# A change to a kernel

A Trainium2 kernel in Tile for eight cores. Each change is traced through the code before it is run; then its result is given, and at the end why.

## The inputs

From the reference program:

~~~python
D_MODEL = 2048
BATCH = 1
SEQ = 256
DEPTH = 1
MIX_W = D_MODEL // 2
DIFF_HEADS = 8
DIFF_HEAD_DIM = MIX_W // DIFF_HEADS // 2
DIFF_V_DIM = 2 * DIFF_HEAD_DIM
CONV_CH = MIX_W
CONV_WIDTH = 31
RET_HEADS = 8
RET_HEAD_DIM = MIX_W // RET_HEADS
N_BRANCH = 3
XATTN_HEADS = 4
XATTN_HEAD_DIM = D_MODEL // XATTN_HEADS
MEM_TOKENS = 256
FFN_HIDDEN = -(-8 * D_MODEL // (3 * 256)) * 256
ROPE_THETA = 10000.0
Q_BLOCK = 128
RET_CHUNK = 128
EPS = 1e-6
NEG_INF = -1e30
IN_SPLITS = [MIX_W, MIX_W, MIX_W,
             2 * CONV_CH,
             MIX_W, MIX_W, MIX_W, MIX_W,
             N_BRANCH * D_MODEL]
IN_COLS = sum(IN_SPLITS)
kernel_name = "hybrid_diffattn_conformer_retention_block"
_drawn_inputs = setup_float32
def setup_float32(seed: int = 0) -> dict:
    key = jax.random.key(0)
    ks = jax.random.split(key, 24)
    f32 = jnp.float32
    def nrm(k, shape, fan_in):
        return jax.random.normal(k, shape, f32) * fan_in ** -0.5
    def gain(k, shape):
        return 1.0 + 0.02 * jax.random.normal(k, shape, f32)
    return {
        "x": jax.random.normal(ks[0], (BATCH, SEQ, D_MODEL), f32),
        "mem": jax.random.normal(ks[1], (BATCH, MEM_TOKENS, D_MODEL), f32),
        "norm_mix": gain(ks[2], (DEPTH, D_MODEL)),
        "w_in": nrm(ks[3], (DEPTH, D_MODEL, IN_COLS), D_MODEL),
        "diff_lambda": 0.1 * jax.random.normal(ks[4], (DEPTH, 4, DIFF_HEAD_DIM), f32),
        "diff_subln": gain(ks[5], (DEPTH, DIFF_V_DIM)),
        "conv_w": nrm(ks[6], (DEPTH, CONV_WIDTH, CONV_CH), CONV_WIDTH),
        "conv_b": 0.02 * jax.random.normal(ks[7], (DEPTH, CONV_CH), f32),
        "conv_ln_g": gain(ks[8], (DEPTH, CONV_CH)),
        "conv_ln_b": 0.02 * jax.random.normal(ks[9], (DEPTH, CONV_CH), f32),
        "ret_gn_g": gain(ks[10], (DEPTH, MIX_W)),
        "w_branch": nrm(ks[11], (DEPTH, N_BRANCH, MIX_W, D_MODEL), MIX_W),
        "w_out": nrm(ks[12], (DEPTH, D_MODEL, D_MODEL), D_MODEL),
        "norm_xattn": gain(ks[13], (DEPTH, D_MODEL)),
        "norm_mem": gain(ks[14], (DEPTH, D_MODEL)),
        "xattn_wq": nrm(ks[15], (DEPTH, D_MODEL, D_MODEL), D_MODEL),
        "xattn_wkv": nrm(ks[16], (DEPTH, D_MODEL, 2 * D_MODEL), D_MODEL),
        "xattn_wo": nrm(ks[17], (DEPTH, D_MODEL, D_MODEL), D_MODEL),
        "norm_ffn": gain(ks[18], (DEPTH, D_MODEL)),
        "ffn_w13": nrm(ks[19], (DEPTH, D_MODEL, 2 * FFN_HIDDEN), D_MODEL),
        "ffn_w2": nrm(ks[20], (DEPTH, FFN_HIDDEN, D_MODEL), FFN_HIDDEN),
        "norm_final": gain(ks[21], (D_MODEL,)),
    }
def setup_float32(seed=0):
    import zlib
    import numpy as np
    out = dict(_drawn_inputs(seed))
    spreads = {}
    factors = {'norm_mix': 2.689,
     'diff_lambda': 8.0,
     'diff_subln': 5.912,
     'conv_b': 4.267,
     'conv_ln_g': 8.0,
     'conv_ln_b': 8.0,
     'ret_gn_g': 8.0,
     'norm_xattn': 8.0,
     'norm_mem': 8.0,
     'norm_ffn': 12.021,
     'norm_final': 7.615}
    for name, (base, spread) in spreads.items():
        noise = np.random.default_rng([zlib.crc32(name.encode()), seed]).standard_normal(out[name].shape)
        drawn = base * np.exp(spread * noise) if base else spread * noise
        out[name] = __import__('jax').numpy.asarray(drawn.astype(out[name].dtype))
    for name, factor in factors.items():
        out[name] = (out[name] * factor).astype(out[name].dtype)
    return out
def setup_inputs():
    return {k: jnp.asarray(v).astype(jnp.bfloat16) for k, v in setup_float32(0).items()}
~~~

## The kernel

This version passes the check below. Parts that the changes do not touch are left out, as marked.

~~~python
import math
import numpy as np
import ml_dtypes
import concourse.bass as bass
import concourse.tile as tile
from concourse import mybir
from concourse.replica_groups import get_cc_xor_peer_info
BF = mybir.dt.bfloat16
HF = mybir.dt.float16
F32 = mybir.dt.float32
ALU = mybir.AluOpType
ACTF = mybir.ActivationFunctionType
AX = mybir.AxisListType
GROUPS = [list(range(8))]
CORES = ("core_a", "core_b", "hbm")
EPS = 1e-6
HID = 704
def input_shard_spec():
    return {
        "conv_w": (None, None, CORES),
        "conv_b": (None, CORES),
        "conv_ln_g": (None, CORES),
# ... lines 23 to 32 left out
def _tables():
    def bf(a):
        return np.asarray(a, np.float32).astype(ml_dtypes.bfloat16)
    ident = np.eye(128, dtype=np.float32)
    def rot(half, blocks):
        p = np.zeros((128, 128), np.float32)
        size = 2 * half
        for b in range(blocks):
            for i in range(half):
                p[b * size + i + half, b * size + i] = -1.0
                p[b * size + i, b * size + i + half] = 1.0
        return p
    mask = np.where(np.arange(128)[None, :] <= np.arange(128)[:, None], 0.0, -1e30)
    t = np.arange(256, dtype=np.float32)
# ... lines 47 to 63 left out
    dec *= 128 ** -0.5
    return bf(ident), packed, trig, dec.reshape(1024, 256).astype(np.float16)
def kernel(tc, ins, outs):
    nc = tc.nc
# ... lines 68 to 79 left out
    OFF = {'wca': 0, 'wcb': 4096, 'wrq': 8192, 'wrk': 12288, 'wtk': 16384, 'wdq': 28672, 'wdk': 32768, 'wg0': 36864, 'wg1': 45056, 'wg2': 53248, 'w13': 0, 'aa0': 45056, 'wkv': 61440, 'wo': 61440, 'gfin': 69632, 'aT0': 73728, 'aT1': 75264, 'wb': 77824, 'aa1': 77824, 'xt': 90112, 'memt': 90112, 'x1a0': 90112, 'x1a1': 94336, 'diag': 98560, 'mT': 98560, 'oa0': 98560, 'oa1': 102656, 'xT': 106752, 'o0': 106752, 'o1': 110848, 'wq': 114944, 'wout': 131328, 'w2': 114944, 'x_junk': 139520, 'm_junk': 151808, 'yall': 139520, 'x2a0': 139520, 'x2a1': 143744, 'mga0': 151808, 'mga1': 156032, 'cst': 151808, 'csta': 153856, 'fa0': 151808, 'fa1': 156032, 'tabs': 77824, 'packed': 164352, 'x10': 164352, 'x11': 165376, 'mgd0': 166400, 'rgs': 167168, 'yc': 168192, 'u': 169216, 'rq_o': 169792, 'rk_o': 170304, 'dq_o': 170816, 'dk_o': 171328, 'x20': 167168, 'x21': 168192, 'x2h0': 169216, 'x2h1': 169728, 'x2l0': 170240, 'x2l1': 170752, 'oT0': 171264, 'x1p0': 57344, 'x1p1': 57888, 'x2p0': 58432, 'x2p1': 58976, 'fp0': 59520, 'fp1': 60064, 'fact0': 90112, 'fth00': 98560, 'fth01': 99968, 'fact1': 94336, 'fth10': 101376, 'fth11': 102784, 'cmu': 155904, 'xn': 114944, 'mn': 0, 'kh': 160256, 'vh': 162304, 'wsrc': 151808}
    from contextlib import ExitStack
    with ExitStack() as st:
        P_ = st.enter_context(tc.tile_pool(name="main", bufs=1))
        BIG = st.enter_context(tc.tile_pool(name="big", bufs=1))
        class P:
            @staticmethod
            def tile(shape, dtype, name):
                if name in OFF:
                    return BIG.tile(shape, dtype, name=name, offset=OFF[name])
                return P_.tile(shape, dtype, name=name)
        st.enter_context(tc.manual_schedule(engines={mybir.EngineType.PE, mybir.EngineType.Pool}))
        WK = st.enter_context(tc.tile_pool(name="wk", bufs=2))
        nhalf = P.tile([128, 4], F32, name="nhalf")
        nc.gpsimd.memset(nhalf[:], -0.5)
        def rsq(dst, src):
            nc.gpsimd.tensor_tensor(dst, src, nhalf[0:src.shape[0], 0:src.shape[1]], op=ALU.pow)
        PS = st.enter_context(tc.tile_pool(name="ps", bufs=1, space=bass.MemoryType.PSUM))
        def psA(shape, name, dtype=F32):
            return PS.tile(shape, dtype, name=name, tag="A", bufs=4)
        def psB(shape, name, dtype=F32):
            return PS.tile(shape, dtype, name=name, tag="B", bufs=2)
        def psC(shape, name, dtype=F32):
            return PS.tile(shape, dtype, name=name, tag="C", bufs=2)
        loads = []
        depth = [3]
        def load(dst, src):
            d = nc.sync.dma_start(out=dst, in_=src)
            if len(loads) >= depth[0]:
                tc.add_manual_dep(
                    d.ins, loads[-depth[0]].ins.name,
                    mybir.DependencyInfo(mybir.DependencyClass.Sync, mybir.DependencyReason.DATA),
                    reason="pace",
                )
            loads.append(d)
            return d
        xt = P.tile([128, 2, 2048], BF, name="xt")
        for t in range(2):
            load(xt[:, t, :], x[0, t * 128:(t + 1) * 128, :])
        ident = P.tile([128, 128], BF, name="ident")
        nc.scalar.dma_start(out=ident[:], in_=ident_d[:, :])
        gv = P.tile([32, 128], BF, name="gv")
        nc.scalar.dma_start(out=gv[0:16, :], in_=ins["norm_mix"][0, :].rearrange("(k p) -> k p", p=128))
        nc.scalar.dma_start(out=gv[16:32, :], in_=ins["norm_mem"][0, :].rearrange("(k p) -> k p", p=128))
        def colload(dst, col0, width, halves=2):
            ks = 16 // halves
            for hh in range(halves):
                load(
                    dst[:, hh * ks:(hh + 1) * ks, :],
                    w_in[0, hh * ks * 128:(hh + 1) * ks * 128, bass.ds(pid * width + col0, width)]
                    .rearrange("(k p) c -> p k c", p=128),
                )
        wca = P.tile([128, 16, 128], BF, name="wca"); colload(wca[:], 3072, 128)
        wcb = P.tile([128, 16, 128], BF, name="wcb"); colload(wcb[:], 4096, 128)
        wg = []
        def gload(b):
            w_ = P.tile([128, 16, 256], BF, name=f"wg{b}")
            colload(w_[:], 9216 + b * 2048, 256)
            wg.append(w_)
        gload(0)
        sv = P.tile([40, 128], BF, name="sv")
# ... lines 141 to 148 left out
        packed = P.tile([128, 384], BF, name="packed")
        nc.sync.dma_start(out=packed[:], in_=packed_d[:, :])
        rotd, rotr, mask = packed[:, 0:128], packed[:, 128:256], packed[:, 256:384]
        wrq = P.tile([128, 16, 128], BF, name="wrq"); colload(wrq[:], 5120, 128)
        tabs = P.tile([128, 4, 256], HF, name="tabs")
        nc.sync.dma_start(out=tabs[:].rearrange("p a b -> p (a b)"), in_=trig_d[:, :])
        wrk = P.tile([128, 16, 128], BF, name="wrk"); colload(wrk[:], 6144, 128)
        dec = P.tile([128, 256], HF, name="dec")
        nc.sync.dma_start(out=dec[:], in_=dec_d[bass.ds(pid * 128, 128), :])
        dl = P.tile([128, 4, 64], BF, name="dl")
# ... lines 159 to 163 left out
        wtk = P.tile([128, 16, 384], BF, name="wtk")
        colload(wtk[:, :, 0:128], 7168, 128)
        colload(wtk[:, :, 128:256], 8192, 128)
        colload(wtk[:, :, 256:384], 2048, 128)
        wdq = P.tile([128, 16, 128], BF, name="wdq"); colload(wdq[:], 0, 128)
        wdk = P.tile([128, 16, 128], BF, name="wdk"); colload(wdk[:], 1024, 128)
        def rms_norm(src, name, dve_tiles=0):
            ss = P.tile([128, 2], F32, name=f"{name}_ss")
            rc = P.tile([128, 2], F32, name=f"{name}_rc")
            s2 = P.tile([128, 2], F32, name=f"{name}_s2")
            junk = P.tile([128, 2048], BF, name=f"{name}_junk")
            sn = P.tile([128, 2, 2048], HF, name=f"{name}n")
            for t in range(2):
                if t < dve_tiles:
                    nc.scalar.activation(junk[:, 0:1024], src[:, t, 0:1024], ACTF.Square, scale=2048 ** -0.5, accum_out=ss[:, t:t + 1])
                    nc.vector.scalar_tensor_tensor(junk[:, 1024:2048], in0=src[:, t, 1024:2048], scalar=1.0 / 2048, in1=src[:, t, 1024:2048],
                                                   op0=ALU.mult, op1=ALU.mult, accum_out=s2[:, t:t + 1])
                    nc.vector.tensor_scalar(rc[:, t:t + 1], ss[:, t:t + 1], s2[:, t:t + 1], EPS, op0=ALU.add, op1=ALU.add)
                else:
                    nc.scalar.activation(junk[:], src[:, t, :], ACTF.Square, scale=2048 ** -0.5, accum_out=ss[:, t:t + 1])
                    nc.vector.tensor_scalar(rc[:, t:t + 1], ss[:, t:t + 1], EPS, None, op0=ALU.add)
                rsq(rc[:, t:t + 1], rc[:, t:t + 1])
                nc.vector.tensor_scalar(sn[:, t, :], src[:, t, :], rc[:, t:t + 1], None, op0=ALU.mult)
            return sn, rc
        def rms_T(sn, gsl, name):
            sT = P.tile([128, 16, 256], HF, name=f"{name}T")
            for g4 in range(4):
                p = psA([128, 4, 256], f"{name}_tp{g4}", HF)
                for t in range(2):
                    for kk in range(4):
                        k = g4 * 4 + kk
                        nc.tensor.transpose(p[:, kk, t * 128:(t + 1) * 128], sn[:, t, k * 128:(k + 1) * 128], ident16[:])
                if g4 % 2 == 0:
                    nc.vector.tensor_tensor(
                        sT[:, g4 * 4:g4 * 4 + 4, :], p[:],
                        gcol[:, gsl + g4 * 4:gsl + g4 * 4 + 4].unsqueeze(2).broadcast_to([128, 4, 256]), op=ALU.mult)
                else:
                    for kk in range(4):
                        k = g4 * 4 + kk
                        nc.scalar.activation(sT[:, k, :], p[:, kk, :], ACTF.Copy, scale=gcol[:, gsl + k:gsl + k + 1])
            return sT
        ident16 = P.tile([128, 128], HF, name="ident16")
        nc.gpsimd.tensor_copy(ident16[:], ident[:])
        wsrc = P.tile([128, 256], HF, name="wsrc")
        nc.vector.memset(wsrc[:], 0.0)
        def warm(n, name):
            p = psC([128, 256], name)
            for i in range(n):
                nc.tensor.matmul(p[:], lhsT=wsrc[:, 0:128], rhs=wsrc[:], start=True, stop=True)
        warm(40, "warm0")
        xn, rx = rms_norm(xt, "x", 1)
        gcol = P.tile([128, 32], F32, name="gcol")
        pt = psC([128, 32], "pt_g", BF)
        nc.tensor.transpose(pt[:], gv[:], ident[0:32, 0:32])
        nc.vector.tensor_copy(gcol[:], pt[:])
        xT = rms_T(xn, 0, "x")
        gload(2)
        memt = P.tile([128, 2, 2048], BF, name="memt")
        for t in range(2):
            load(memt[:, t, :], mem[0, t * 128:(t + 1) * 128, :])
        xs = P.tile([128, 2, 256], BF, name="xs")
        load(xs[:], x[0, :, bass.ds(pid * 256, 256)].rearrange("(t p) c -> p t c", p=128))
        wkv = P.tile([128, 16, 512], BF, name="wkv")
# ... lines 227 to 229 left out
        wb = P.tile([128, 3, 8, 256], BF, name="wb")
        for b in range(3):
            load(wb[:, b], ins["w_branch"][0, b, :, :].rearrange("(k p) c -> p k c", p=128))
        def kload(dst, src, pieces=2):
            ks = 16 // pieces
            for hh in range(pieces):
                load(dst[:, hh * ks:(hh + 1) * ks, :],
                     src[hh * ks * 128:(hh + 1) * ks * 128, :].rearrange("(k p) c -> p k c", p=128))
        wout = P.tile([128, 16, 256], BF, name="wout"); kload(wout[:], ins["w_out"][0, :, :])
        wq = P.tile([128, 16, 512], BF, name="wq"); kload(wq[:], ins["xattn_wq"][0, :, :], 4)
        class Exchange:
            def __init__(self, outs, stream):
                self.ctx = tc.collective(replica_groups=GROUPS, shared_outs=outs, sems=len(outs), stream=stream)
                self.cc = self.ctx.__enter__()
            def gather(self, i, dst, src):
                inc = self.cc.remote_dma_broadcast_einops(dst, src, remote_sem=self.cc.sems[i], repeat="R p f -> S p R f")
                self.cc.wait_inc(self.cc.sems[i], inc, acquire=[dst])
            def swap(self, i, dst, mine):
                for arm in tc.SwitchCoreId([mybir.EngineType.Pool], n=128):
                    par = arm.logical % 2
                    peer = get_cc_xor_peer_info(arm.logical, 1)
                    self.cc.remote_dma(dst[:, par], mine, remote_sem=self.cc.sems[i], pid=peer.peer_pid,
                                       routing_id=peer.peer_routing_id, dma_engine_mask=peer.peer_dma_mask)
                    self.cc.wait_inc(self.cc.sems[i], bin(peer.peer_dma_mask).count("1"), acquire=[dst[:, 1 - par]])
            def close(self):
                self.ctx.__exit__(None, None, None)
        def projT(w_, c0, name):
            p = psA([128, 256], name)
            for k in range(16):
                nc.tensor.matmul(p[:], lhsT=w_[:, k, c0:c0 + 128], rhs=xT[:, k, :], start=k == 0, stop=k == 15)
            return p
        def rope_raw(p, name):
            raw = WK.tile([128, 256], HF, name=f"{name}_raw", tag="b", bufs=5)
            nc.scalar.copy(raw[:], p[:])
            return raw
        def rope_fin(p, raw, rotm, ti, name):
            pr_ = psB([128, 256], f"{name}_rot")
            nc.tensor.matmul(pr_[:], lhsT=rotm, rhs=raw[:], start=True, stop=True)
            t1 = WK.tile([128, 256], F32, name=f"{name}_t1", tag="f", bufs=10)
            nc.vector.tensor_tensor(t1[:], p[:], tabs[:, ti, :], op=ALU.mult)
            t2 = WK.tile([128, 256], F32, name=f"{name}_t2", tag="f", bufs=10)
            nc.vector.tensor_tensor(t2[:], pr_[:], tabs[:, ti + 1, :], op=ALU.mult)
            o = P.tile([128, 256], HF, name=f"{name}_o")
            nc.vector.tensor_tensor(o[:], t1[:], t2[:], op=ALU.add)
            return o
        pca = projT(wca, 0, "pca")
        can = WK.tile([128, 256], F32, name="can", tag="f", bufs=10)
        nc.scalar.activation(can[:], pca[:], ACTF.Copy, scale=0.5)
        pcb = projT(wcb, 0, "pcb")
        cth = WK.tile([128, 256], F32, name="cth", tag="f", bufs=10)
        nc.scalar.activation(cth[:], pcb[:], ACTF.Tanh, scale=0.5)
        u = P.tile([128, 286], HF, name="u")
        nc.vector.memset(u[:, 0:30], 0.0)
        nc.vector.scalar_tensor_tensor(u[:, 30:286], in0=cth[:], scalar=1.0, in1=can[:], op0=ALU.add, op1=ALU.mult)
        gth = P.tile([128, 3, 2, 256], HF, name="gth")
        def gate(b, c):
            p = projT(wg[b], c * 128, f"pg{b}{c}")
            nc.scalar.activation(gth[:, b, c, :], p[:], ACTF.Tanh, scale=0.5)
        gate(0, 0)
        scol = P.tile([128, 40], F32, name="scol")
# ... lines 290 to 292 left out
        lnh = P.tile([128, 2], F32, name="lnh")
        nc.vector.tensor_scalar_mul(lnh[:], scol[:, 32:34], 0.5)
        sub8 = P.tile([128, 1], F32, name="sub8")
        nc.vector.tensor_scalar_mul(sub8[:], scol[:, 35:36], 0.8)
        identf = P.tile([128, 128], F32, name="identf")
        nc.gpsimd.tensor_copy(identf[:], ident[:])
        ones = P.tile([128, 128], BF, name="ones")
        nc.gpsimd.memset(ones[:], 1.0)
        onesf = P.tile([128, 128], F32, name="onesf")
        nc.gpsimd.memset(onesf[:], 1.0)
        lp = P.tile([128, 2, 64], F32, name="lp")
        nc.vector.tensor_tensor(lp[:], dl[:, 0::2, :], dl[:, 1::2, :], op=ALU.mult)
        ls = P.tile([128, 2], F32, name="ls")
        nc.vector.tensor_reduce(ls[:], lp[:], axis=AX.X, op=ALU.add)
        le = P.tile([128, 2], F32, name="le")
        nc.scalar.activation(le[:], ls[:], ACTF.Exp)
        nlam = P.tile([128, 1], F32, name="nlam")
        nc.vector.scalar_tensor_tensor(nlam[:], in0=le[:, 1:2], scalar=-0.2, in1=le[:, 0:1], op0=ALU.add, op1=ALU.subtract)
        diag = P.tile([128, 31, 128], BF, name="diag")
# ... lines 312 to 314 left out
        gate(0, 1)
        prq = projT(wrq, 0, "prq")
        rqraw = rope_raw(prq, "rq")
        pconv = psB([128, 256], "pconv")
        for k in range(31):
            nc.tensor.matmul(pconv[:], lhsT=diag[:, k, :], rhs=u[:, k:k + 256], start=k == 0, stop=k == 30)
        yc = P.tile([128, 256], F32, name="yc")
        nc.vector.tensor_scalar(yc[:], pconv[:], scol[:, 31:32], None, op0=ALU.add)
        ycb = WK.tile([128, 2, 256], HF, name="ycb", bufs=1)
        nc.scalar.activation(ycb[:, 0, :], pconv[:], ACTF.Identity, bias=scol[:, 31:32])
        nc.scalar.activation(ycb[:, 1, :], pconv[:], ACTF.Square, bias=scol[:, 31:32])
        rqT = rope_fin(prq, rqraw, rotr, 2, "rq")
        prk = projT(wrk, 0, "prk")
        rkraw = rope_raw(prk, "rk")
        pst = psB([128, 4], "pst")
        for i in range(4):
            nc.tensor.matmul(pst[:, i:i + 1], lhsT=ycb[:, i // 2, (i % 2) * 128:(i % 2 + 1) * 128], rhs=ones[:, 0:1], start=True, stop=True)
        cst = P.tile([128, 4], F32, name="cst")
        nc.vector.tensor_copy(cst[:], pst[:])
        csta = P.tile([128, 8, 4], F32, name="csta")
# ... lines 335 to 337 left out
        rv = P.tile([128, 2, 128], HF, name="rv")
        dv = P.tile([128, 2, 128], HF, name="dv")
        rgs = P.tile([128, 2, 128], F32, name="rgs")
        def tk(t):
            p = psA([128, 384], f"ptk{t}")
            for k in range(16):
                nc.tensor.matmul(p[:], lhsT=xT[:, k, t * 128:(t + 1) * 128], rhs=wtk[:, k, :], start=k == 0, stop=k == 15)
            nc.vector.tensor_copy(rv[:, t, :], p[:, 0:128])
            nc.scalar.copy(dv[:, t, :], p[:, 256:384])
            th = WK.tile([128, 128], F32, name=f"rgth{t}", tag="rgth")
            nc.scalar.activation(th[:], p[:, 128:256], ACTF.Tanh, scale=0.5)
            nc.vector.scalar_tensor_tensor(rgs[:, t, :], in0=th[:], scalar=1.0, in1=p[:, 128:256], op0=ALU.add, op1=ALU.mult)
        yrT = P.tile([128, 256], HF, name="yrT")
        def ret_scores(t):
            sc = []
            for kb in range(t + 1):
                p = psB([128, 128], f"prs{t}{kb}")
                nc.tensor.matmul(p[:], lhsT=rkT[:, kb * 128:(kb + 1) * 128], rhs=rqT[:, t * 128:(t + 1) * 128], start=True, stop=True)
                s_ = WK.tile([128, 128], HF, name=f"rsc{t}{kb}", tag=f"rsc{kb}")
                d0 = 0 if kb == t else 128
                nc.vector.tensor_tensor(s_[:], p[:], dec[:, d0:d0 + 128], op=ALU.mult)
                sc.append(s_)
            return sc
        def ret_out(t, sc):
            py = psB([128, 128], f"pry{t}")
            for kb in range(t + 1):
                nc.tensor.matmul(py[:], lhsT=sc[kb][:], rhs=rv[:, kb, :], start=kb == 0, stop=kb == t)
            bs = WK.tile([128, 6], F32, name=f"rbs{t}", tag="rbs")
            nc.vector.bn_stats(bs[:], py[:])
            ba = WK.tile([128, 2], F32, name=f"rba{t}", tag="rba")
            nc.vector.bn_aggr(ba[:], bs[:])
            rs = WK.tile([128, 1], F32, name=f"rrs{t}", tag="rrs")
            nc.vector.tensor_scalar(rs[:], ba[:, 1:2], EPS, None, op0=ALU.add)
            rsq(rs[:], rs[:])
            yn = WK.tile([128, 128], F32, name=f"ryn{t}", tag="ryn")
            nc.vector.tensor_scalar(yn[:], py[:], ba[:, 0:1], rs[:], op0=ALU.subtract, op1=ALU.mult)
            yb_ = WK.tile([128, 128], HF, name=f"ryb{t}", tag="ryb")
            nc.vector.scalar_tensor_tensor(yb_[:], in0=yn[:], scalar=0.5, in1=rgs[:, t, :], op0=ALU.mult, op1=ALU.mult)
            return yb_
        def ret_T(t, yb_):
            pT = psC([128, 128], f"pryT{t}", HF)
            nc.tensor.transpose(pT[:], yb_[:], ident16[:])
            nc.scalar.activation(yrT[:, t * 128:(t + 1) * 128], pT[:], ACTF.Copy, scale=scol[:, 34:35])
        gate(1, 0)
        rkT = rope_fin(prk, rkraw, rotr, 2, "rk")
        gate(1, 1)
        tk(0)
        tk(1)
        yall = P.tile([128, 3, 8, 256], HF, name="yall")
        PAIR = [P.tile([128, 2, 2, 256], HF, name=n) for n in ("kh", "vh")]
        kvs = P.tile([128, 4, 256], HF, name="kvs")
        xy = Exchange([yall[:, 0], yall[:, 1], yall[:, 2], PAIR[0][:], PAIR[1][:]], "y")
        rsc0 = ret_scores(0)
        mn, rm = rms_norm(memt, "m")
        pdq = projT(wdq, 0, "pdq")
        dqraw = rope_raw(pdq, "dq")
        rsc1 = ret_scores(1)
        csm = WK.tile([128, 4], F32, name="csm")
        nc.vector.tensor_reduce(csm[:], csta[:].rearrange("p r f -> p f r"), axis=AX.X, op=ALU.add)
        nc.vector.tensor_scalar(csm[:], csm[:], 1.0 / 1024, None, op0=ALU.mult)
        cm2 = WK.tile([128, 2], F32, name="cm2")
        nc.vector.tensor_tensor(cm2[:], csm[:, 0:2], csm[:, 0:2], op=ALU.mult)
        nc.vector.tensor_tensor(csm[:, 2:4], csm[:, 2:4], cm2[:], op=ALU.subtract)
        nc.vector.tensor_scalar(csm[:, 2:4], csm[:, 2:4], 0.0, EPS, op0=ALU.max, op1=ALU.add)
        rsq(csm[:, 2:4], csm[:, 2:4])
        ryb0 = ret_out(0, rsc0)
        pdk = projT(wdk, 0, "pdk")
        dkraw = rope_raw(pdk, "dk")
        ryb1 = ret_out(1, rsc1)
        dqT = rope_fin(pdq, dqraw, rotd, 0, "dq")
        gate(2, 0)
        dkT = rope_fin(pdk, dkraw, rotd, 0, "dk")
        ret_T(0, ryb0)
        gate(2, 1)
        ret_T(1, ryb1)
        xy.gather(2, yall[:, 2], yrT[:])
        yaT = P.tile([128, 256], HF, name="yaT")
        def diff_scores(t):
            kw = (t + 1) * 128
            ps = []
            for m in range(2):
                p = psB([128, 256], f"pds{t}{m}")
                sl = slice(m * 64, m * 64 + 64)
                if t == 1:
                    nc.tensor.matmul(p[:, 0:128], lhsT=dqT[sl, 128:256], rhs=dkT[sl, 0:128], start=True, stop=True)
                nc.tensor.matmul(p[:, t * 128:kw], lhsT=dqT[sl, t * 128:kw], rhs=dkT[sl, t * 128:kw], start=True, stop=False)
                nc.tensor.matmul(p[:, t * 128:kw], lhsT=ident[:], rhs=mask, start=False, stop=True)
                ps.append(p)
            es, coef = [], []
            for m in range(2):
                p = ps[m]
                mx = WK.tile([128, 1], F32, name=f"dmx{t}{m}", tag=f"dmx{m}")
                nc.vector.tensor_reduce(mx[:], p[:, 0:kw], axis=AX.X, op=ALU.max)
                nc.vector.tensor_scalar_mul(mx[:], mx[:], -0.125)
                e = WK.tile([128, 256], F32, name=f"de{t}{m}", tag="f", bufs=10)
                sm = WK.tile([128, 1], F32, name=f"dsm{t}{m}", tag=f"dsm{m}")
                nc.scalar.activation(e[:, 0:kw], p[:, 0:kw], ACTF.Exp, bias=mx[:], scale=0.125, accum_out=sm[:])
                nc.vector.reciprocal(sm[:], sm[:])
                es.append(e)
                coef.append(sm)
            nc.vector.tensor_tensor(coef[1][:], coef[1][:], nlam[:], op=ALU.mult)
            nc.vector.tensor_scalar(es[1][:, 0:kw], es[1][:, 0:kw], coef[1][:], None, op0=ALU.mult)
            w_ = WK.tile([128, 256], HF, name=f"dw{t}", tag="b", bufs=5)
            nc.vector.scalar_tensor_tensor(w_[:, 0:kw], in0=es[0][:, 0:kw], scalar=coef[0][:], in1=es[1][:, 0:kw], op0=ALU.mult, op1=ALU.add)
            return w_
        def diff_T(t, w_):
            kw = (t + 1) * 128
            pT = psC([128, 256], f"pdwT{t}", HF)
            for kb in range(t + 1):
                nc.tensor.transpose(pT[:, kb * 128:(kb + 1) * 128], w_[:, kb * 128:(kb + 1) * 128], ident16[:])
            wT = WK.tile([128, 256], HF, name=f"dwT{t}", tag="b", bufs=5)
            nc.vector.tensor_copy(wT[:, 0:kw], pT[:, 0:kw])
            return wT
        def diff_out(t, wT):
            py = psB([128, 128], f"pdy{t}")
            for kb in range(t + 1):
                nc.tensor.matmul(py[:], lhsT=wT[:, kb * 128:(kb + 1) * 128], rhs=dv[:, kb, :], start=kb == 0, stop=kb == t)
            jk = WK.tile([128, 128], F32, name=f"djk{t}", tag="djk")
            s2 = WK.tile([128, 1], F32, name=f"ds2{t}", tag="ds2")
            nc.scalar.activation(jk[:], py[:], ACTF.Square, accum_out=s2[:])
            nc.vector.tensor_scalar(s2[:], s2[:], 1.0 / 128, EPS, op0=ALU.mult, op1=ALU.add)
            rsq(s2[:], s2[:])
            yn = WK.tile([128, 128], HF, name=f"dyn{t}", tag="dyn")
            nc.vector.tensor_scalar(yn[:], py[:], s2[:], None, op0=ALU.mult)
            return yn
        def diff_fin(t, yn):
            pT2 = psC([128, 128], f"pdyT{t}", HF)
            nc.tensor.transpose(pT2[:], yn[:], ident16[:])
            nc.scalar.activation(yaT[:, t * 128:(t + 1) * 128], pT2[:], ACTF.Copy, scale=sub8[:])
        def own_half(i):
            nc.vector.tensor_copy(PAIR[i][:, bass.ds(pid_dve % 2, 1)].rearrange("p r a b -> p (r a b)"),
                                  kvs[:, 2 * i:2 * i + 2, :].rearrange("p a b -> p (a b)"))
        def kv_k(c):
            p = psA([128, 256], f"pk{c}")
            for k in range(16):
                nc.tensor.matmul(p[:], lhsT=wkv[:, k, c * 128:(c + 1) * 128], rhs=mT[:, k, :], start=k == 0, stop=k == 15)
            nc.vector.tensor_copy(kvs[:, c, :], p[:])
        def kv_v(t):
            p = psA([128, 256], f"pv{t}")
            for k in range(16):
                nc.tensor.matmul(p[:], lhsT=mT[:, k, t * 128:(t + 1) * 128], rhs=wkv[:, k, 256:512], start=k == 0, stop=k == 15)
            nc.scalar.copy(kvs[:, 2 + t, :], p[:])
        dw0 = diff_scores(0)
        pcs = psB([128, 512], "pcs")
        for i in range(4):
            nc.tensor.matmul(pcs[:, i * 128:(i + 1) * 128], lhsT=csm[:, i:i + 1].broadcast_to([128, 128]), rhs=identf[:], start=True, stop=True)
        cmu = P.tile([128, 2, 256], F32, name="cmu")
        nc.scalar.copy(cmu[:].rearrange("p a b -> p (a b)"), pcs[:])
        ycn = WK.tile([128, 256], F32, name="ycn", tag="f", bufs=10)
        nc.vector.tensor_tensor(ycn[:], yc[:], cmu[:, 0, :], op=ALU.subtract)
        nc.vector.tensor_tensor(ycn[:], ycn[:], cmu[:, 1, :], op=ALU.mult)
        zh = WK.tile([128, 256], F32, name="zh", tag="f", bufs=10)
        nc.vector.tensor_scalar(zh[:], ycn[:], lnh[:, 0:1], lnh[:, 1:2], op0=ALU.mult, op1=ALU.add)
        zth = WK.tile([128, 256], F32, name="zth", tag="f", bufs=10)
        nc.scalar.activation(zth[:], zh[:], ACTF.Tanh)
        ybT = P.tile([128, 256], HF, name="ybT")
        nc.vector.scalar_tensor_tensor(ybT[:], in0=zth[:], scalar=1.0, in1=zh[:], op0=ALU.add, op1=ALU.mult)
        xy.gather(1, yall[:, 1], ybT[:])
        mT = rms_T(mn, 16, "m")
        kv_k(0)
        dw1 = diff_scores(1)
        wT0 = diff_T(0, dw0)
        kv_k(1)
        xy.swap(3, PAIR[0], kvs[:, 0:2, :])
        yn0 = diff_out(0, wT0)
        wT1 = diff_T(1, dw1)
        kv_v(0)
        yn1 = diff_out(1, wT1)
        diff_fin(0, yn0)
        kv_v(1)
        diff_fin(1, yn1)
        xy.gather(0, yall[:, 0], yaT[:])
        xy.swap(4, PAIR[1], kvs[:, 2:4, :])
        xy.close()
        w13 = P.tile([128, 16, 2 * HID], BF, name="w13")
        for hh in range(8):
# ... lines 514 to 518 left out
        PW = 264
        def pack_pre(pay, val, gcols, name, scale=None):
            sq = WK.tile([128, 2, 128], BF, name=f"{name}_sq", tag="b", bufs=5)
            nc.scalar.activation(sq[:], val, ACTF.Square)
            for c in range(2):
                if scale is None:
                    nc.vector.tensor_scalar(pay[:, c * 128:(c + 1) * 128], val[:, c, :], gcols[:, c:c + 1], None, op0=ALU.mult)
                else:
                    nc.vector.scalar_tensor_tensor(pay[:, c * 128:(c + 1) * 128], in0=val[:, c, :], scalar=gcols[:, c:c + 1], in1=scale, op0=ALU.mult, op1=ALU.mult)
            return sq
        def pack_post(pay, sq, name):
            p = psB([128, 1], f"{name}_ps")
            for c in range(2):
                nc.tensor.matmul(p[:], lhsT=sq[:, c, :], rhs=ones[:, 0:1], start=c == 0, stop=c == 1)
            nc.vector.tensor_copy(pay[:, 256:258].bitcast(F32), p[:])
        def branch(t):
            ts_ = slice(t * 128, (t + 1) * 128)
            ms = []
            for b in (1, 2, 0):
# ... lines 538 to 541 left out
                m = WK.tile([128, 2, 128], F32, name=f"mg{t}{b}", tag="f", bufs=10)
                nc.vector.scalar_tensor_tensor(m[:], in0=gth[:, b, :, ts_], scalar=1.0, in1=p[:], op0=ALU.add, op1=ALU.mult)
                ms.append(m)
            nc.vector.tensor_tensor(ms[0][:], ms[0][:], ms[1][:], op=ALU.add)
            mg = P.tile([128, 2, 128], HF, name=f"mgd{t}")
            nc.vector.tensor_tensor(mg[:], ms[0][:], ms[2][:], op=ALU.add)
            xm.gather(t, mga[t][:], mg[:].rearrange("p a b -> p (a b)"))
        def wout_mm(t, mga, mid=None):
            ts_ = slice(t * 128, (t + 1) * 128)
            p = psA([128, 2, 128], f"pwo{t}")
            for c in range(2):
# ... lines 553 to 556 left out
            x1 = P.tile([128, 2, 128], F32, name=f"x1{t}")
            nc.vector.scalar_tensor_tensor(x1[:], in0=p[:], scalar=0.5, in1=xres[:, :, ts_], op0=ALU.mult, op1=ALU.add)
            pay = P.tile([128, PW], HF, name=f"x1p{t}")
            nc.vector.memset(pay[:, 256:PW], 0.0)
            sq = pack_pre(pay, x1, scol[:, 36:38], f"x1{t}", rxm[:, ts_])
            return x1, pay, sq
        def x1_send(t, pay, sq):
            pack_post(pay, sq, f"x1{t}")
            x1x.gather(t, x1a[t][:].bitcast(F32), pay[:].bitcast(F32))
        def q_mm(t, x1a):
# ... lines 567 to 571 left out
            qT = WK.tile([128, 4, 64], HF, name=f"qT{t}", tag="b", bufs=5)
            nc.scalar.copy(qT[:], pq[:])
            ss = WK.tile([128, 1], F32, name=f"xss{t}", tag="xss")
# ... lines 575 to 578 left out
            sc = WK.tile([64, 1], F32, name=f"xsc{t}", tag="xsc")
# ... lines 580 to 582 left out
        def scores(t, qT, sc):
# ... lines 584 to 586 left out
            mx = WK.tile([64, 1], F32, name=f"xmx{t}", tag="xmx")
            nc.vector.tensor_reduce(mx[:], p[:], axis=AX.X, op=ALU.max)
            nc.vector.scalar_tensor_tensor(mx[:], in0=mx[:], scalar=-1.0, in1=sc[:], op0=ALU.mult, op1=ALU.mult)
            e = WK.tile([64, 256], F32, name=f"xe{t}", tag="f", bufs=10)
            sm = WK.tile([64, 1], F32, name=f"xsm{t}", tag="xsm")
            nc.scalar.activation(e[:], p[:], ACTF.Exp, bias=mx[:], scale=sc[:], accum_out=sm[:])
            nc.vector.reciprocal(sm[:], sm[:])
            pn = WK.tile([64, 256], HF, name=f"xpn{t}", tag="b", bufs=5)
            nc.vector.tensor_scalar(pn[:], e[:], sm[:], None, op0=ALU.mult)
            return pn
        def pT_(t, pn):
            pT = psC([128, 2, 64], f"pxT{t}", HF)
            for mt in range(2):
                nc.tensor.transpose(pT[:, mt, :], pn[:, mt * 128:(mt + 1) * 128], ident16[0:64, 0:64])
            wT = WK.tile([128, 2, 64], HF, name=f"xwT{t}", tag="b", bufs=5)
            nc.vector.tensor_copy(wT[:], pT[:])
            return wT
        def pv(t, wT):
            po = psB([128, 4, 64], f"pxo{t}")
            for d in range(4):
                for mt in range(2):
                    nc.tensor.matmul(po[:, d, :], lhsT=PAIR[1][:, d // 2, mt, (d % 2) * 128:(d % 2 + 1) * 128], rhs=wT[:, mt, :], start=mt == 0, stop=mt == 1)
            oT = P.tile([128, 4, 64], HF, name=f"oT{t}")
            nc.vector.tensor_copy(oT[:], po[:])
            ox.gather(t, oa[t][:].rearrange("p r a b -> p r (a b)"), oT[:].rearrange("p a b -> p (a b)"))
        def wo_mm(t, oa, x1, mid=None):
# ... lines 613 to 620 left out
            x2 = P.tile([128, 2, 128], F32, name=f"x2{t}")
            nc.vector.tensor_tensor(x2[:], p[:], x1[:], op=ALU.add)
            pay = P.tile([128, PW], BF, name=f"x2p{t}")
# ... lines 624 to 626 left out
        def x2_send(t, x2, pay, sq):
            pack_post(pay, sq, f"x2{t}")
            x2x.gather(t, x2a[t][:].bitcast(F32), pay[:].bitcast(F32))
            hi = P.tile([128, 2, 128], BF, name=f"x2h{t}")
            nc.scalar.copy(hi[:], x2[:])
            lo = P.tile([128, 2, 128], BF, name=f"x2l{t}")
            nc.vector.tensor_tensor(lo[:], x2[:], hi[:], op=ALU.subtract)
            return x2a[t], hi, lo
        def ffn1(t, x2a, mid=None):
            ss = WK.tile([128, 1], F32, name=f"fss{t}", tag="fss")
            nc.vector.tensor_reduce(ss[:], x2a[:, :, 256:258].bitcast(F32).rearrange("p r o -> p (r o)"), axis=AX.X, op=ALU.add)
            r = WK.tile([128, 2], F32, name=f"fr{t}", tag="fr")
# ... lines 639 to 641 left out
            act = P.tile([128, 768], BF, name=f"fact{t}")
            nc.vector.memset(act[:, HID:768], 0.0)
            for hh in range(2):
# ... lines 645 to 653 left out
                th = P.tile([128, 352], F32, name=f"fth{t}{hh}")
# ... lines 655 to 658 left out
        def act_send(t, act):
            aT = P.tile([128, 6, 128], BF, name=f"aT{t}")
            pT = psC([128, 6, 128], f"pfT{t}", BF)
            for j in range(6):
                nc.tensor.transpose(pT[:, j, :], act[:, j * 128:(j + 1) * 128], ident[:])
            nc.vector.tensor_copy(aT[:, 0:3, :], pT[:, 0:3, :])
            nc.scalar.copy(aT[:, 3:6, :], pT[:, 3:6, :])
            ax.gather(t, aa[t][:].rearrange("p r a b -> p r (a b)"), aT[:].rearrange("p a b -> p (a b)"))
        def ffn2(t, aa, hi, lo, mid=None):
# ... lines 668 to 676 left out
            pay = P.tile([128, PW], BF, name=f"fp{t}")
            nc.vector.memset(pay[:, 256:PW], 0.0)
            nc.vector.tensor_tensor(pay[:, 0:256], p[:], gfin[:], op=ALU.mult)
            jk = WK.tile([128, 256], F32, name=f"fjk{t}", tag="f", bufs=10)
            nc.scalar.activation(jk[:], p[:], ACTF.Square, accum_out=pay[:, 256:258].bitcast(F32))
            final[0].gather(t, fa[t][:].bitcast(F32), pay[:].bitcast(F32))
            ss = WK.tile([128, 1], F32, name=f"gss{t}", tag="gss")
# ... lines 684 to 686 left out
            o = P.tile([128, 8, 256], BF, name=f"o{t}")
# ... lines 688 to 692 left out
        sel = P.tile([128, 64], F32, name="sel")
        nc.vector.tensor_copy(sel[:], identf[:, bass.ds((pid_dve % 2) * 64, 64)])
        rcm = P.tile([128, 2], F32, name="rcm")
        nc.vector.tensor_scalar_min(rcm[:], rx[:], 1.0)
        rc2 = P.tile([128, 2], F32, name="rc2")
        nc.vector.tensor_tensor(rc2[:], rcm[:], rcm[:], op=ALU.mult)
        rce = P.tile([128, 2], F32, name="rce")
# ... lines 700 to 704 left out
        rxm = P.tile([128, 256], F32, name="rxm")
        nc.vector.tensor_copy(rxm[:], pb[:])
        xres = P.tile([128, 2, 256], F32, name="xres")
# ... lines 708 to 712 left out
        mga = [P.tile([128, 8, 256], HF, name=f"mga{t}") for t in range(2)]
# ... lines 714 to 720 left out
        x1a = [P.tile([128, 8, PW], HF, name=f"x1a{t}") for t in range(2)]
        x1x = Exchange([x1a[0][:], x1a[1][:]], "x")
        def send1(t):
            x1_send(t, x1s[t][1], x1s[t][2])
        x1s[0] = wout_mm(0, mga[0])
        x1s[1] = wout_mm(1, mga[1], lambda: send1(0))
        wo = P.tile([128, 16, 256], BF, name="wo"); kload(wo[:], ins["xattn_wo"][0, :, :])
        send1(1)
        x1x.close()
        oa = [P.tile([128, 8, 4, 64], HF, name=f"oa{t}") for t in range(2)]
# ... lines 731 to 743 left out
        x2a = [P.tile([128, 8, PW], BF, name=f"x2a{t}") for t in range(2)]
        x2x = Exchange([x2a[0][:], x2a[1][:]], "x")
        def send2(t):
            r2[t] = x2_send(t, *x2s[t])
# ... lines 748 to 751 left out
        gfin = P.tile([128, 256], BF, name="gfin")
        w2 = P.tile([128, 8, 6, 256], BF, name="w2")
# ... lines 754 to 761 left out
        aa = [P.tile([128, 8, 6, 128], BF, name=f"aa{t}") for t in range(2)]
# ... lines 763 to 765 left out
        fa = [P.tile([128, 8, PW], BF, name=f"fa{t}") for t in range(2)]
        final = []
        def send3():
            act_send(1, act1)
            ax.close()
            final.append(Exchange([fa[0][:], fa[1][:]], "x"))
# ... lines 772 to 775 left out
~~~

## The check

Each version is built for the chip and then run in the instruction-level simulator with its race detector on. The run must end, and the outputs must be finite and agree with the reference within bounds. A version can fail by a data race, a semaphore race, a deadlock, NaN or inf, wrong values, a read of memory that it has not written, or a refusal by the build. The simulator fills memory that was never written with NaN and refuses most reads of bytes that still belong to an earlier tile. Tile gives a tile its slot at its first write; tiles of one tag take their slots in the order in which the code first writes them, while other ready work may be reordered; a deadlock over slots is found when the kernel is built.

## Change 1, to the kernel above

~~~diff
--- before.py
+++ after.py
@@ -88,7 +88,7 @@
                 if name in OFF:
                     return BIG.tile(shape, dtype, name=name, offset=OFF[name])
                 return P_.tile(shape, dtype, name=name)
-        st.enter_context(tc.manual_schedule(engines={mybir.EngineType.PE, mybir.EngineType.Pool}))
+        st.enter_context(tc.manual_schedule(engines={mybir.EngineType.PE, mybir.EngineType.Pool, mybir.EngineType.DVE, mybir.EngineType.Activation}))
         WK = st.enter_context(tc.tile_pool(name="wk", bufs=2))
         nhalf = P.tile([128, 4], F32, name="nhalf")
         nc.gpsimd.memset(nhalf[:], -0.5)
@@ -167,27 +167,34 @@
         colload(wtk[:, :, 256:384], 2048, 128)
         wdq = P.tile([128, 16, 128], BF, name="wdq"); colload(wdq[:], 0, 128)
         wdk = P.tile([128, 16, 128], BF, name="wdk"); colload(wdk[:], 1024, 128)
-        def rms_norm(src, name, dve_tiles=0):
-            ss = P.tile([128, 2], F32, name=f"{name}_ss")
-            rc = P.tile([128, 2], F32, name=f"{name}_rc")
-            s2 = P.tile([128, 2], F32, name=f"{name}_s2")
-            junk = P.tile([128, 2048], BF, name=f"{name}_junk")
-            sn = P.tile([128, 2, 2048], HF, name=f"{name}n")
-            for t in range(2):
-                if t < dve_tiles:
-                    nc.scalar.activation(junk[:, 0:1024], src[:, t, 0:1024], ACTF.Square, scale=2048 ** -0.5, accum_out=ss[:, t:t + 1])
+        class Norm:
+            def __init__(self, src, name, dve_tiles=0):
+                self.src, self.dve_tiles = src, dve_tiles
+                self.ss = P.tile([128, 2], F32, name=f"{name}_ss")
+                self.rc = P.tile([128, 2], F32, name=f"{name}_rc")
+                self.s2 = P.tile([128, 2], F32, name=f"{name}_s2")
+                self.junk = P.tile([128, 2048], BF, name=f"{name}_junk")
+                self.out = P.tile([128, 2, 2048], HF, name=f"{name}n")
+            def squares(self, t):
+                src, junk = self.src, self.junk
+                c = slice(t, t + 1)
+                if t < self.dve_tiles:
+                    nc.scalar.activation(junk[:, 0:1024], src[:, t, 0:1024], ACTF.Square, scale=2048 ** -0.5, accum_out=self.ss[:, c])
                     nc.vector.scalar_tensor_tensor(junk[:, 1024:2048], in0=src[:, t, 1024:2048], scalar=1.0 / 2048, in1=src[:, t, 1024:2048],
-                                                   op0=ALU.mult, op1=ALU.mult, accum_out=s2[:, t:t + 1])
-                    nc.vector.tensor_scalar(rc[:, t:t + 1], ss[:, t:t + 1], s2[:, t:t + 1], EPS, op0=ALU.add, op1=ALU.add)
+                                                   op0=ALU.mult, op1=ALU.mult, accum_out=self.s2[:, c])
                 else:
-                    nc.scalar.activation(junk[:], src[:, t, :], ACTF.Square, scale=2048 ** -0.5, accum_out=ss[:, t:t + 1])
-                    nc.vector.tensor_scalar(rc[:, t:t + 1], ss[:, t:t + 1], EPS, None, op0=ALU.add)
-                rsq(rc[:, t:t + 1], rc[:, t:t + 1])
-                nc.vector.tensor_scalar(sn[:, t, :], src[:, t, :], rc[:, t:t + 1], None, op0=ALU.mult)
-            return sn, rc
-        def rms_T(sn, gsl, name):
-            sT = P.tile([128, 16, 256], HF, name=f"{name}T")
-            for g4 in range(4):
+                    nc.scalar.activation(junk[:], src[:, t, :], ACTF.Square, scale=2048 ** -0.5, accum_out=self.ss[:, c])
+            def rstd(self, t):
+                c = slice(t, t + 1)
+                if t < self.dve_tiles:
+                    nc.vector.tensor_scalar(self.rc[:, c], self.ss[:, c], self.s2[:, c], EPS, op0=ALU.add, op1=ALU.add)
+                else:
+                    nc.vector.tensor_scalar(self.rc[:, c], self.ss[:, c], EPS, None, op0=ALU.add)
+                rsq(self.rc[:, c], self.rc[:, c])
+            def scale(self, t):
+                nc.vector.tensor_scalar(self.out[:, t, :], self.src[:, t, :], self.rc[:, t:t + 1], None, op0=ALU.mult)
+        def rms_T(sT, sn, gsl, name, groups=range(4)):
+            for g4 in groups:
                 p = psA([128, 4, 256], f"{name}_tp{g4}", HF)
                 for t in range(2):
                     for kk in range(4):
@@ -201,7 +208,6 @@
                     for kk in range(4):
                         k = g4 * 4 + kk
                         nc.scalar.activation(sT[:, k, :], p[:, kk, :], ACTF.Copy, scale=gcol[:, gsl + k:gsl + k + 1])
-            return sT
         ident16 = P.tile([128, 128], HF, name="ident16")
         nc.gpsimd.tensor_copy(ident16[:], ident[:])
         wsrc = P.tile([128, 256], HF, name="wsrc")
@@ -211,12 +217,18 @@
             for i in range(n):
                 nc.tensor.matmul(p[:], lhsT=wsrc[:, 0:128], rhs=wsrc[:], start=True, stop=True)
         warm(40, "warm0")
-        xn, rx = rms_norm(xt, "x", 1)
+        xnorm = Norm(xt, "x", 1)
+        xn, rx = xnorm.out, xnorm.rc
+        for t in range(2):
+            xnorm.squares(t)
+            xnorm.rstd(t)
+            xnorm.scale(t)
         gcol = P.tile([128, 32], F32, name="gcol")
         pt = psC([128, 32], "pt_g", BF)
         nc.tensor.transpose(pt[:], gv[:], ident[0:32, 0:32])
         nc.vector.tensor_copy(gcol[:], pt[:])
-        xT = rms_T(xn, 0, "x")
+        xT = P.tile([128, 16, 256], HF, name="xT")
+        rms_T(xT, xn, 0, "x")
         gload(2)
         memt = P.tile([128, 2, 2048], BF, name="memt")
         for t in range(2):
@@ -369,6 +381,8 @@
             rs = WK.tile([128, 1], F32, name=f"rrs{t}", tag="rrs")
             nc.vector.tensor_scalar(rs[:], ba[:, 1:2], EPS, None, op0=ALU.add)
             rsq(rs[:], rs[:])
+            return py, ba, rs
+        def ret_norm(t, py, ba, rs):
             yn = WK.tile([128, 128], F32, name=f"ryn{t}", tag="ryn")
             nc.vector.tensor_scalar(yn[:], py[:], ba[:, 0:1], rs[:], op0=ALU.subtract, op1=ALU.mult)
             yb_ = WK.tile([128, 128], HF, name=f"ryb{t}", tag="ryb")
@@ -388,10 +402,6 @@
         kvs = P.tile([128, 4, 256], HF, name="kvs")
         xy = Exchange([yall[:, 0], yall[:, 1], yall[:, 2], PAIR[0][:], PAIR[1][:]], "y")
         rsc0 = ret_scores(0)
-        mn, rm = rms_norm(memt, "m")
-        pdq = projT(wdq, 0, "pdq")
-        dqraw = rope_raw(pdq, "dq")
-        rsc1 = ret_scores(1)
         csm = WK.tile([128, 4], F32, name="csm")
         nc.vector.tensor_reduce(csm[:], csta[:].rearrange("p r f -> p f r"), axis=AX.X, op=ALU.add)
         nc.vector.tensor_scalar(csm[:], csm[:], 1.0 / 1024, None, op0=ALU.mult)
@@ -400,17 +410,28 @@
         nc.vector.tensor_tensor(csm[:, 2:4], csm[:, 2:4], cm2[:], op=ALU.subtract)
         nc.vector.tensor_scalar(csm[:, 2:4], csm[:, 2:4], 0.0, EPS, op0=ALU.max, op1=ALU.add)
         rsq(csm[:, 2:4], csm[:, 2:4])
-        ryb0 = ret_out(0, rsc0)
+        pdq = projT(wdq, 0, "pdq")
+        dqraw = rope_raw(pdq, "dq")
+        rsc1 = ret_scores(1)
+        ro0 = ret_out(0, rsc0)
         pdk = projT(wdk, 0, "pdk")
         dkraw = rope_raw(pdk, "dk")
-        ryb1 = ret_out(1, rsc1)
+        ro1 = ret_out(1, rsc1)
+        mnorm = Norm(memt, "m")
+        mnorm.squares(0)
+        mnorm.squares(1)
         dqT = rope_fin(pdq, dqraw, rotd, 0, "dq")
+        ryb0 = ret_norm(0, *ro0)
+        ryb1 = ret_norm(1, *ro1)
         gate(2, 0)
         dkT = rope_fin(pdk, dkraw, rotd, 0, "dk")
         ret_T(0, ryb0)
-        gate(2, 1)
         ret_T(1, ryb1)
         xy.gather(2, yall[:, 2], yrT[:])
+        gate(2, 1)
+        mnorm.rstd(0)
+        mnorm.rstd(1)
+        mnorm.scale(0)
         yaT = P.tile([128, 256], HF, name="yaT")
         def diff_scores(t):
             kw = (t + 1) * 128
@@ -423,18 +444,25 @@
                 nc.tensor.matmul(p[:, t * 128:kw], lhsT=dqT[sl, t * 128:kw], rhs=dkT[sl, t * 128:kw], start=True, stop=False)
                 nc.tensor.matmul(p[:, t * 128:kw], lhsT=ident[:], rhs=mask, start=False, stop=True)
                 ps.append(p)
-            es, coef = [], []
+            es, coef, mxs = [], [], []
             for m in range(2):
                 p = ps[m]
                 mx = WK.tile([128, 1], F32, name=f"dmx{t}{m}", tag=f"dmx{m}")
                 nc.vector.tensor_reduce(mx[:], p[:, 0:kw], axis=AX.X, op=ALU.max)
+                mxs.append(mx)
+            for m in range(2):
+                p, mx = ps[m], mxs[m]
                 nc.vector.tensor_scalar_mul(mx[:], mx[:], -0.125)
                 e = WK.tile([128, 256], F32, name=f"de{t}{m}", tag="f", bufs=10)
                 sm = WK.tile([128, 1], F32, name=f"dsm{t}{m}", tag=f"dsm{m}")
                 nc.scalar.activation(e[:, 0:kw], p[:, 0:kw], ACTF.Exp, bias=mx[:], scale=0.125, accum_out=sm[:])
-                nc.vector.reciprocal(sm[:], sm[:])
                 es.append(e)
                 coef.append(sm)
+            return es, coef
+        def diff_weights(t, es, coef):
+            kw = (t + 1) * 128
+            for m in range(2):
+                nc.vector.reciprocal(coef[m][:], coef[m][:])
             nc.vector.tensor_tensor(coef[1][:], coef[1][:], nlam[:], op=ALU.mult)
             nc.vector.tensor_scalar(es[1][:, 0:kw], es[1][:, 0:kw], coef[1][:], None, op0=ALU.mult)
             w_ = WK.tile([128, 256], HF, name=f"dw{t}", tag="b", bufs=5)
@@ -457,6 +485,8 @@
             nc.scalar.activation(jk[:], py[:], ACTF.Square, accum_out=s2[:])
             nc.vector.tensor_scalar(s2[:], s2[:], 1.0 / 128, EPS, op0=ALU.mult, op1=ALU.add)
             rsq(s2[:], s2[:])
+            return py, s2
+        def diff_norm(t, py, s2):
             yn = WK.tile([128, 128], HF, name=f"dyn{t}", tag="dyn")
             nc.vector.tensor_scalar(yn[:], py[:], s2[:], None, op0=ALU.mult)
             return yn
@@ -477,12 +507,16 @@
             for k in range(16):
                 nc.tensor.matmul(p[:], lhsT=mT[:, k, t * 128:(t + 1) * 128], rhs=wkv[:, k, 256:512], start=k == 0, stop=k == 15)
             nc.scalar.copy(kvs[:, 2 + t, :], p[:])
-        dw0 = diff_scores(0)
+        d0 = diff_scores(0)
         pcs = psB([128, 512], "pcs")
         for i in range(4):
             nc.tensor.matmul(pcs[:, i * 128:(i + 1) * 128], lhsT=csm[:, i:i + 1].broadcast_to([128, 128]), rhs=identf[:], start=True, stop=True)
         cmu = P.tile([128, 2, 256], F32, name="cmu")
         nc.scalar.copy(cmu[:].rearrange("p a b -> p (a b)"), pcs[:])
+        mnorm.scale(1)
+        dw0 = diff_weights(0, *d0)
+        mT = P.tile([128, 16, 256], HF, name="mT")
+        rms_T(mT, mnorm.out, 16, "m", (0, 1))
         ycn = WK.tile([128, 256], F32, name="ycn", tag="f", bufs=10)
         nc.vector.tensor_tensor(ycn[:], yc[:], cmu[:, 0, :], op=ALU.subtract)
         nc.vector.tensor_tensor(ycn[:], ycn[:], cmu[:, 1, :], op=ALU.mult)
@@ -493,20 +527,23 @@
         ybT = P.tile([128, 256], HF, name="ybT")
         nc.vector.scalar_tensor_tensor(ybT[:], in0=zth[:], scalar=1.0, in1=zh[:], op0=ALU.add, op1=ALU.mult)
         xy.gather(1, yall[:, 1], ybT[:])
-        mT = rms_T(mn, 16, "m")
+        rms_T(mT, mnorm.out, 16, "m", (2, 3))
+        wT0 = diff_T(0, dw0)
+        d1 = diff_scores(1)
         kv_k(0)
-        dw1 = diff_scores(1)
-        wT0 = diff_T(0, dw0)
+        dw1 = diff_weights(1, *d1)
+        do0 = diff_out(0, wT0)
+        wT1 = diff_T(1, dw1)
         kv_k(1)
         xy.swap(3, PAIR[0], kvs[:, 0:2, :])
-        yn0 = diff_out(0, wT0)
-        wT1 = diff_T(1, dw1)
+        yn0 = diff_norm(0, *do0)
+        do1 = diff_out(1, wT1)
+        diff_fin(0, yn0)
         kv_v(0)
-        yn1 = diff_out(1, wT1)
-        diff_fin(0, yn0)
-        kv_v(1)
+        yn1 = diff_norm(1, *do1)
         diff_fin(1, yn1)
         xy.gather(0, yall[:, 0], yaT[:])
+        kv_v(1)
         xy.swap(4, PAIR[1], kvs[:, 2:4, :])
         xy.close()
         w13 = P.tile([128, 16, 2 * HID], BF, name="w13")
~~~

### Trace

1. The diff in order.
 - `manual_schedule` adds DVE and Activation to PE and Pool.
 - `rms_norm` becomes class `Norm` with `squares`, `rstd`, `scale`; `rms_T` takes `sT` and `groups`, PSUM tag A.
 - The x path makes `xnorm`, `xn`, `rx`, and allocates `xT` itself.
 - `ret_out` returns `py, ba, rs`; `ret_norm` holds the last reads of `py` (tag B, 2 slots).
 - The `csm` block moves ahead of `pdq`. `squares` of m moves after `ro1`; `ret_norm` comes after the `dqT` rope. `gate(2, 1)` moves after the gather of `yall[:, 2]`; `rstd` and `scale(0)` follow.
 - `diff_scores` is split into maxima and exponentials, with `diff_weights` after; `diff_out` is split into `diff_out` and `diff_norm`.
 - `mT` is allocated and filled in two halves; the tail (`kv_k`, `kv_v`, swaps) is reordered.

2. Engine list. With `mybir.EngineType.DVE, mybir.EngineType.Activation` added, the instructions of Vector and Scalar are issued in the order the code writes them. The Trainium skill's PSUM page says that the ScalarE and VectorE queues are strict FIFO, so an instruction that waits at the head holds all behind it. Every value or slot that a Vector instruction waits for must therefore not depend on a later Vector instruction. This is the rule applied below.

3. `Norm` for x. For t=0 (`dve_tiles` 1) `squares` writes `ss[:,0]` and `s2[:,0]`; `rstd` reads both, then `rsq` on Pool; `scale` reads `rc`. For t=1 only `ss[:,1]` is written, and the else branch reads only it. No unwritten `s2` column is read. `xn, rx = xnorm.out, xnorm.rc` gives the later `rx[:]` its name. The two `rms_T` calls pass a written destination; for x, groups 0 to 3 cover k 0..15. Names and shapes are unchanged.

4. Places of the m norm. `m_junk` at 151808 is 2048 × 2 = 4096 B, up to 155904, so it covers `cst` at 151808 and `csta` at 153856. `squares(0)` now comes after the `csm` reduce that reads `csta`, so the last reader precedes the overwriting. `cmu` starts at 155904, exactly at the end. `mn` at 0 covers 8192 B, that is `wca` and `wcb`, both read by `pca` and `pcb` long before. `mT` at 98560 is 16 × 256 × 2 = 8192 B, ending at 106752 where `xT` starts; it covers `diag`, whose reader `pconv` came earlier. These orders are all old reader before new writer in the code.

5. `csm` move. `csm` reads `csta`, whose gather lies in left-out lines before. The `rsq(csm[:, 2:4], ...)` on Pool follows Vector work on the same tile. Is there a cycle with `ret_scores(0)` before it? `prs00` is read by its own `tensor_tensor` before `csm`, so nothing of it waits on later work.

6. Split `ret_out`, the slots of tag B. `psB` uses `tag="B", bufs=2`, and A 4 + B 2 + C 2 fill the 8 banks, so B has exactly two. The B tiles from here, in order of first write: `prs00`, `prs10`, `prs11`, `pry0`, `pry1`, `dq_rot`, `dk_rot`, `pds00`, `pds01`, `pcs`. Take slots 0 and 1: `prs00` in 0, `prs10` in 1, `prs11` in 0 after `prs00` is read by its mask multiply. `pry0` takes 1 after `prs10` is read; `pry1` takes 0 after `prs11` is read. Both earlier reads stand in `ret_scores(1)`, before `ret_out(0)`, so this far all goes on.

7. Who frees `pry0` and `pry1`? In `ret_out` the read is `nc.vector.bn_stats(bs[:], py[:])`. In `ret_norm` there is one more: `nc.vector.tensor_scalar(yn[:], py[:], ba[:, 0:1], rs[:], ...)`. A slot is freed after all accessors of the tile, so each `pry` lives until its `yn` instruction.

8. What stands between? The code runs `ro1 = ret_out(1, rsc1)`, then the `squares`, then `dqT = rope_fin(pdq, dqraw, rotd, 0, "dq")`, and only then `ryb0 = ret_norm(0, *ro0)` and `ryb1 = ret_norm(1, *ro1)`. Inside `rope_fin`: `pr_ = psB([128, 256], f"{name}_rot")` first written by the `rotm` matmul. That is a third live B tile: `pry0` and `pry1` are both still held.

9. Can the wait resolve? The `dq_rot` matmul on PE waits for a release of `pry0` or `pry1`. That needs `yn` of `ret_norm(0)` or `ret_norm(1)` on Vector. In the Vector order, before it, stand `t1` (reads `pdq`, may run) and `t2`: `nc.vector.tensor_tensor(t2[:], pr_[:], tabs[:, ti + 1, :], ...)`, which reads `dq_rot`. So `t2` waits for the matmul, the matmul for a slot, the slot for `yn`, and `yn` for `t2` in the fixed Vector order. If Vector were free, `yn` could be drawn ahead of `t2`, its inputs `ba` and `rs` being ready; the first hunk takes that freedom away. The cycle closes on every schedule.

10. Could `dq_rot` take a different tag or could PE go on? `psB` fixes the tag and PE is in the manual list, so the matmul stays at its place. Nor can a read of `pry0` be dropped: `yn` does use `py[:]`. No escape in the printed lines.

11. The rest, briefly. `diff_scores(0)` holds `pds00`, `pds01`; their last readers are the two Exp, both before `pcs` in code; for its slot `pcs` then waits on ACT work ahead. In the tail `pdy0` is read by `diff_norm(0)`, and `pdy1` is written after that, while at most the `pds1x` tiles, already read by Exp, precede them. `coef` reciprocals keep their order after `accum_out`. Tag "b" with 5 slots: `dqraw`, `dkraw` are read on PE early, so `dw0`, `wT0`, `dw1`, `wT1` find room. `rms_T` groups (0, 1) and (2, 3) both precede `kv_k(0)`, so `mT` is complete when read. No other fault is seen there; the left-out parts (`branch`, `ffn1`, `wo_mm` and others) are not judged.

12. Weighing. The one fault is the cycle of step 9: two slots of tag B held by `pry0` and `pry1`, with `dq_rot` wanted before the Vector instructions that release them. It does not depend on timing, and slot cycles are found when the kernel is built, ahead of any run. The forecast is a deadlock.

Verdict before the run: it deadlocks (chance of passing: 4 in 100).

### Result

The version deadlocked.

~~~text
concourse.bass_interp.DeadlockException: Deadlock detected!
Tile dq_rot_716 (needed by I-717, InstMatmult from kernel.py::279) is waiting for a slot of tag 'B' of pool 'ps' (bufs=2); all of that tag's slots are held by pry0_671, pry1_699.
Tile wb_293 (needed by I-294, InstDMACopy from kernel.py::107) is waiting for a slot of tag 'offset=77824 bytes=12288 bufs=1 align_bytes=32' of pool 'big' (bufs=1); live tiles on the bytes of that tag's free slots: tabs_147.
If the tiles on a line above must be live at the same time, raise bufs= for their tag or give some of them another tag.
If tiles on the same bytes must be live at the same time, give one of them other bytes, for example with offset= or a larger ring window.
Core 0, ins I-298, InstDMACopy from kernel.py::107 deadlocked waiting for instruction I-294, InstDMACopy from kernel.py::107 to complete in instruction I-298
Core 0, ins I-299, InstDMACopy from kernel.py::107 deadlocked waiting for instruction I-295, InstDMACopy from kernel.py::107 to complete in instruction I-299
Core 0, ins I-721, InstTensorTensor from kernel.py::283 deadlocked waiting for instruction I-717, InstMatmult from kernel.py::279 to complete in instruction I-721
Core 0, ins I-723, InstTensorTensor from kernel.py::285 deadlocked waiting for instruction I-721, InstTensorTensor from kernel.py::283 to complete in instruction I-723
Core 0, ins I-725, InstTensorScalarPtr from kernel.py::387 deadlocked waiting for instruction I-723, InstTensorTensor from kernel.py::285 to start in instruction I-725
Core 0, ins I-727, InstTensorScalarPtr from kernel.py::389 deadlocked waiting for instruction I-725, In
~~~

## Trying a fix

Step 9 found this cycle. In the message, I-717 is the `dq_rot` matmul, kept out of tag B by pry0_671 and pry1_699; I-721 and I-723 are `t2` and the sum behind it; I-725 is `yn`. `wb` only waits for `tabs`. Running `ret_norm(0)` first frees one slot.

~~~diff
--- before.py
+++ after.py
@@ -421,6 +421,6 @@
         mnorm.squares(0)
         mnorm.squares(1)
+        ryb0 = ret_norm(0, *ro0)
         dqT = rope_fin(pdq, dqraw, rotd, 0, "dq")
-        ryb0 = ret_norm(0, *ro0)
         ryb1 = ret_norm(1, *ro1)
         gate(2, 0)
~~~

`yn` of `pry0` now precedes `t2` on Vector, so `dq_rot` takes the slot of `pry0`. `ret_norm(1)` frees `pry1` before `dk_rot` is wanted; at most two B tiles live together. `dkT` then ends the use of `tabs`, and `wb` can load. No byte is added. The remaining risk is another slot cycle on the fixed Vector and Scalar orders in the left-out later stages, which this deadlock could have hidden. Chance of passing: 82 in 100.

The patched version passed the check.

The pass confirms that one earlier `ret_norm(0)` breaks the circle, and that no second fault hid behind it under this check; the patched version was not run on a chip. The patch cures the fault. It gives up only the place of `ret_norm(0)`, that is its `yn` and `yb_`, behind the `dqT` rope; `ret_norm(1)` keeps its place. Moving both calls ahead of that rope would also free a slot. The forecast's risk in the later stages was a guess at left-out lines.

## Why change 1 failed

The rule comes from the code and the build's message: `psB` gives tag B `bufs=2`, and a slot is freed only after all accessors of its tile have run. Before the change both reads of `py` stood inside `ret_out`, ahead of `dqT = rope_fin(...)`, and Vector was outside `manual_schedule`, so a ready `yn` could also be drawn ahead of a waiting `t2`.

On a chip. The build stops while the instructions are being ordered, so no program exists and nothing reaches a chip.

The trace in hindsight. Steps 7 to 9 decided it: two live `pry` tiles, `dq_rot` as the third, and `yn` behind `t2` in the fixed Vector order.

Step 3 is false in "The two `rms_T` calls pass a written destination": the new code has three calls, one for `xT` and two for `mT`. Both destinations are only allocated beforehand, and `rms_T` makes the first write.

The result settles step 10: nothing lets the matmul escape. Step 11 found no second fault, and the patched version, with the same tail, passed. Step 5 rests in part on left-out lines for the `csta` gather.

To carry over. When a change moves the last access of a tile that shares slots, or fixes the order of an engine that accesses it, count the live tiles of that tag at each new first write. Where all slots are held, at least one releasing access must not wait, through data, a slot or a fixed engine order, for anything that needs the new tile.
